# A change to a kernel

A Trainium2 kernel in raw Bass. Each change is traced through the code before it is run; then its result is given, and at the end why.

## The inputs

From the reference program:

~~~python
D_MODEL = 1024
BATCH = 1
SEQ = 256
DEPTH = 4
N_MIXERS = 3
N_FOX_LAYERS = (DEPTH + 2) // 3
N_HGRN_LAYERS = (DEPTH + 1) // 3
N_CONV_LAYERS = DEPTH // 3
FOX_HEADS = 16
FOX_HEAD_DIM = D_MODEL // FOX_HEADS
FOX_BLOCK = 128
FOX_IN_WIDTH = 3 * D_MODEL + FOX_HEADS
FORGET_BIAS_INIT = 1.0
HGRN_EXPAND = 128
HGRN_HEADS = D_MODEL // HGRN_EXPAND
HGRN_KEY_DIM = HGRN_EXPAND
HGRN_VAL_DIM = D_MODEL // HGRN_HEADS
HGRN_KEY_WIDTH = HGRN_HEADS * HGRN_KEY_DIM
HGRN_VAL_WIDTH = HGRN_HEADS * HGRN_VAL_DIM
HGRN_IN_WIDTH = 2 * HGRN_KEY_WIDTH + 2 * HGRN_VAL_WIDTH
HGRN_CHUNK = 64
CONV_WIDTH = 3
N_GROUPS = 4
EXPERTS_PER_GROUP = 8
N_EXPERTS = N_GROUPS * EXPERTS_PER_GROUP
TOP_K = 2
EXPERT_DIM = 256
DEEPNORM_ALPHA = (2 * DEPTH) ** 0.25
DEEPNORM_BETA = (8 * DEPTH) ** -0.25
LN_EPS = 1e-5
RMS_EPS = 1e-6
kernel_name = 'hybrid_fox_hgrn2_shortconv_hmoe_deepnorm'
_drawn_inputs = setup_inputs
def setup_inputs(seed: int = 0) -> dict:
    key = jax.random.key(seed)
    ks = jax.random.split(key, 22)
    d = D_MODEL
    return {
        'x': _normal(ks[0], (BATCH, SEQ, d), 1.0),
        'ln_mix_g': 1.0 + _normal(ks[1], (DEPTH, d), 0.02),
        'ln_mix_b': _normal(ks[2], (DEPTH, d), 0.02),
        'ln_ffn_g': 1.0 + _normal(ks[3], (DEPTH, d), 0.02),
        'ln_ffn_b': _normal(ks[4], (DEPTH, d), 0.02),
        'fox_w_in': _normal(ks[5], (N_FOX_LAYERS, d, FOX_IN_WIDTH), d ** -0.5),
        'fox_b_f': FORGET_BIAS_INIT + _normal(ks[6], (N_FOX_LAYERS, FOX_HEADS), 0.1),
        'fox_w_out': _normal(ks[7], (N_FOX_LAYERS, d, d), d ** -0.5 * DEEPNORM_BETA),
        'hgrn_w_in': _normal(ks[8], (N_HGRN_LAYERS, d, HGRN_IN_WIDTH), d ** -0.5),
        'hgrn_lb_logits': _normal(ks[9], (DEPTH, HGRN_KEY_WIDTH), 0.1),
        'hgrn_norm_g': 1.0 + _normal(ks[10], (N_HGRN_LAYERS, HGRN_VAL_DIM), 0.02),
        'hgrn_w_out': _normal(ks[11], (N_HGRN_LAYERS, HGRN_VAL_WIDTH, d), HGRN_VAL_WIDTH ** -0.5 * DEEPNORM_BETA),
        'conv_w_in': _normal(ks[12], (N_CONV_LAYERS, d, 3 * d), d ** -0.5),
        'conv_w': _normal(ks[13], (N_CONV_LAYERS, CONV_WIDTH, d), CONV_WIDTH ** -0.5),
        'conv_w_out': _normal(ks[14], (N_CONV_LAYERS, d, d), d ** -0.5 * DEEPNORM_BETA),
        'moe_w_group': _normal(ks[15], (DEPTH, d, N_GROUPS), d ** -0.5),
        'moe_b_group': _normal(ks[16], (DEPTH, N_GROUPS), 0.01),
        'moe_w_expert': _normal(ks[17], (DEPTH, d, N_EXPERTS), d ** -0.5),
        'moe_b_expert': _normal(ks[18], (DEPTH, N_EXPERTS), 0.01),
        'moe_w_gate': _normal(ks[19], (DEPTH, N_EXPERTS, d, EXPERT_DIM), d ** -0.5),
        'moe_w_up': _normal(ks[20], (DEPTH, N_EXPERTS, d, EXPERT_DIM), d ** -0.5),
        'moe_w_down': _normal(ks[21], (DEPTH, N_EXPERTS, EXPERT_DIM, d), EXPERT_DIM ** -0.5 * DEEPNORM_BETA),
    }
def setup_inputs(seed=0):
    import zlib
    import numpy as np
    out = dict(_drawn_inputs(seed))
    spreads = {}
    factors = {'fox_b_f': 3.877,
     'hgrn_lb_logits': 6.402,
     'hgrn_norm_g': 7.12,
     'moe_b_group': 8.0,
     'moe_b_expert': 8.0}
    for name, (base, spread) in spreads.items():
        noise = np.random.default_rng([zlib.crc32(name.encode()), seed]).standard_normal(out[name].shape)
        drawn = base * np.exp(spread * noise) if base else spread * noise
        out[name] = __import__('jax').numpy.asarray(drawn.astype(out[name].dtype))
    for name, factor in factors.items():
        out[name] = (out[name] * factor).astype(out[name].dtype)
    return out
~~~

## The kernel

This version passes the check below. Parts that the changes do not touch are left out, as marked.

~~~python
import math
from contextlib import ExitStack
import numpy as np
import concourse.bass as bass
from concourse import mybir
F32 = mybir.dt.float32
I32 = mybir.dt.int32
ACT = mybir.ActivationFunctionType
ALU = mybir.AluOpType
AX = mybir.AxisListType.X
P = 128
D = 1024
KD = D // P
T = 256
TC = T // P
DEPTH = 4
HEADS, HD = 16, 64
HH, HK = 8, 128
CW = 3
NG, EG = 4, 8
NE = NG * EG
ED = 256
FC = ED // P
HB = 512
NH = D // HB
LN_EPS, RMS_EPS = 1e-5, 1e-6
ALPHA = float((2 * DEPTH) ** 0.25)
BIG = 1e30
QE = 4
W = P // QE
NQ = NE // QE
NW = T // W
GU = 4
QU = GU + FC
UNIT = 4096
RING = 6
assert QU % RING == 0
EARLY = 3
# ... lines 39 to 41 left out
FREE = 1
KINDS = [layer % 3 for layer in range(DEPTH)]
IN_UNITS = {0: 6, 1: 8, 2: 6}
# ... lines 45 to 47 left out
MOE_BASE = [MIX_BASE[l] + MIX_UNITS[KINDS[l]] for l in range(DEPTH)]
LEVELS = [64, 32, 16, 8, 4, 2, 1]
NL = len(LEVELS) + 1
def constants():
# ... lines 52 to 70 left out
    at, n = {}, 0
    for name, a in parts.items():
        at[name] = (n, n + a.shape[1])
# ... lines 74 to 76 left out
EARLY_AT = 6160
# ... lines 78 to 81 left out
        self.of = {"A": 0, "V": 0}
        self.user, self.before = {}, {}
# ... lines 84 to 88 left out
        self.before[key] = self.user.get(bank)
        self.user[bank] = key
    def mark(self, name, banks):
        self.before[name] = [self.user[b] for b in banks if b in self.user]
def plan():
# ... lines 94 to 103 left out
    for l in range(DEPTH):
        kind = KINDS[l]
# ... lines 106 to 167 left out
def build(nc, a, out):
    with ExitStack() as ctx:
        def sb(name, shape, dt=F32):
            return ctx.enter_context(nc.sbuf_tensor(name, shape, dt))
        def sem(name):
            return ctx.enter_context(nc.semaphore(name))
# ... lines 174 to 178 left out
        work = sb("work", [P, EARLY_AT + EARLY * UNIT])
        extra = work[:, O_AT + TC * D:]
        small = sb("small", [P, 512])
# ... lines 182 to 185 left out
        psum = ctx.enter_context(nc.psum_tensor("psum", [P, 8, HB], F32))
# ... lines 187 to 189 left out
        alpha_i, causal, iota, rev = (table(n) for n in ("alpha", "causal", "iota", "rev"))
        spans = table("spans")
        masks = const[:, CONST_AT["masks"][0]:CONST_AT["ident"][1]]
        def region(t, at, shape):
            n = int(np.prod(shape))
            v = t[:, at:at + n]
            if len(shape) == 1:
                return v
            names = "abcd"[:len(shape)]
            spec = f"p ({' '.join(names)}) -> p {' '.join(names)}"
            return v.rearrange(spec, **{k: s for k, s in zip(names[:-1], shape[:-1])})
        qa = region(work, 0, [HEADS, T])
        ka = region(work, 4096, [HEADS, T])
        v_sb = region(work, 8192, [TC, D])
        o_sb = region(work, O_AT, [TC, D])
        cum = region(work, O_AT, [2, T])
        lf = region(work, O_AT + 512, [TC, HEADS])
        lf_t = region(work, O_AT + 544, [TC, HEADS])
        lf_z = region(work, O_AT + 576, [TC, HEADS])
        wf = region(work, 5504, [KD, HEADS])
        bf = region(work, 5632, [HEADS])
        sm = region(extra, 0, [3, 384])
        pT = region(extra, 1152, [2, 384])
        psums = region(extra, 1920, [HEADS, TC])
        nmax = region(extra, 1952, [3, TC])
        rsum = region(extra, 1958, [2, TC])
        qT = region(work, 0, [HH, T])
        kT = region(work, 2048, [HH, T])
        fg = region(work, 4096, [TC, D])
        i_sb = region(work, 6144, [TC, D])
        sg_sb = region(work, 8192, [TC, D])
        lbs = region(work, O_AT, [2, D])
        lb_diag = region(work, 6144, [2, KD, P])
        qk = region(extra, 0, [2, TC, NL, P])
# ... lines 224 to 235 left out
        sel = region(work, 2048, [2, TC, P])
        selg = region(work, 2560, [2, TC, P])
        silu_g = region(work, 3072, [ED])
        h_sb = region(work, 3328, [ED])
        hT = region(work, 3584, [FC + TC, P])
        y_sb = region(work, 4096, [D])
        stats = region(small, 0, [TC, 2, 6])
        mv = region(small, 24, [TC, 2])
        ve = region(small, 28, [TC])
        lnv = region(small, 30, [TC])
        rstd = region(small, 32, [TC])
        nt = region(small, 34, [TC])
# ... lines 248 to 261 stand in the diff
        den = region(small, 230, [TC])
        w1 = region(small, 232, [TC])
        w2 = region(small, 234, [TC])
        cmax = region(small, 236, [1])
        lb_in_sb = region(small, 240, [DEPTH, KD])
        lb_e = region(small, 272, [DEPTH, KD])
        lb_m = region(small, 304, [KD])
        lb_s = region(small, 312, [KD])
        lb_v = region(small, 320, [2, KD])
        picked = region(work, 5120, [TC, NE])
        gates = region(work, 5184, [TC, NE])
        rank = region(work, 5248, [TC, NE])
# ... lines 274 to 285 stand in the diff
        var_ready, seed_ready = sem("var_ready"), sem("seed_ready")
        ones_set = sem("ones_set")
        dve_step, act_step = sem("dve_step"), sem("act_step")
        lfz_ready, lfe_ready, lf_ready = sem("lfz_ready"), sem("lfe_ready"), sem("lf_ready")
        nmax_ready, p_ready = sem("nmax_ready"), sem("p_ready")
        fg_ready, log_ready = sem("fg_ready"), sem("log_ready")
        lbx_ready, lbe_ready, diag_ready = sem("lbx_ready"), sem("lbe_ready"), sem("diag_ready")
        sg_ready, qd_ready, kd_ready, sc_ready, ssq_ready, on_ready = (
            sem(n) for n in ("sg_ready", "qd_ready", "kd_ready", "sc_ready", "ssq_ready", "on_ready"))
        ssqe_ready, rms_seed = sem("ssqe_ready"), sem("rms_seed")
# ... lines 296 to 302 stand in the diff
        more_in = [sem(f"more_in{s}") for s in range(RING)]
        out_written = sem("out_written")
        def spare(sems):
            return FREE if sems is more else 0
        def filled(key):
            return bank_filled, FILLS.no[key]
        def drained(key):
            return drained_by[FILLS.drainer[key]], FILLS.count[key]
        def bank(key, n=HB, at=0):
            return psum[:, FILLS.bank[key], at:at + n]
        def landed(n):
            return unit_in[n % RING], 32 * (n // RING + 1)
        def slot(n):
            return ring[:, n % RING, :]
        def early_slot(u):
            return region(work, EARLY_AT + u * UNIT, [UNIT])
        def used(n):
            for l in range(DEPTH):
                if MOE_BASE[l] <= n < MOE_BASE[l] + NQ * QU - EARLY:
                    v = n - MOE_BASE[l]
                    return unit_used, NQ * QU * l + (v if v < FIRST_EARLY else v + EARLY) + 1
# ... lines 324 to 330 stand in the diff
                    return filled((name, l, 2 * (m % 2) + 1))
        def more_path(eng, l, runs, body):
            eng.wait_ge(most_ready, l + 1)
            over = eng.value_load(most[0:1, l:l + 1], min_val=0, max_val=1)
            with eng.If(over > 0):
                body(l, runs)
            return over + runs
        block = ctx.enter_context(nc.Block())
        @block.sync
        def _(sp):
            w_in = {0: a["fox_w_in"], 1: a["hgrn_w_in"], 2: a["conv_w_in"]}
            w_out = {0: a["fox_w_out"], 1: a["hgrn_w_out"], 2: a["conv_w_out"]}
            def mixer(l):
                kind, j = KINDS[l], KINDS[:l].count(KINDS[l])
                for m in range(MIX_UNITS[kind]):
                    n = MIX_BASE[l] + m
                    if m < IN_UNITS[kind]:
                        col = (HGRN_ORDER[m] if kind == 1 else m) * HB
                        src = w_in[kind][j].rearrange("(p k) c -> p k c", k=KD)[:, :, col:col + HB]
                    else:
                        col = (m - IN_UNITS[kind]) * HB
                        src = w_out[kind][j].rearrange("(k p) c -> p k c", p=P)[:, :, col:col + HB]
                    dst = slot(n).rearrange("p (k c) -> p k c", k=KD)
                    if n >= RING:
                        sp.wait_ge(*used(n - RING))
                    for g in range(2):
                        sp.dma_start(dst[:, 4 * g:4 * g + 4, :],
                                     src[:, 4 * g:4 * g + 4, :]).then_inc(unit_in[n % RING], 16)
            def quad_unit(l, e0, u, to, into):
                if u < GU:
                    dst = to.rearrange("p (t e k) -> p t e k", t=2, e=QE)
                    step = KD // GU * ED
                    for t, w in enumerate((a["moe_w_gate"], a["moe_w_up"])):
# ... lines 364 to 373 stand in the diff
                elif KINDS[l] == 0 and u < 2:
                    sp.wait_ge(*filled(("O", l, HEADS - 1) if u == 0 else ("oT", l, TC - 1, 1)))
                quad_unit(l, 0, FIRST_EARLY + u, early_slot(u), early_in[u])
            def experts(l):
                early_unit(l, EARLY - 1)
                for v in range(FIRST_EARLY + QU):
                    n = MOE_BASE[l] + v
                    if v == RING - NH:
                        for u in range(EARLY - 1):
                            early_unit(l, u)
                    sp.wait_ge(*used(n - RING))
# ... lines 385 to 388 left out
                with sp.Fori(2, NQ) as q:
                    for u in range(QU):
                        s = (MOE_BASE[l] + FIRST_EARLY + u) % RING
                        sp.wait_ge(unit_used, q * QU + (NQ * QU * l + u + 1 - RING))
                        quad_unit(l, q * QE, u, ring[:, s, :], unit_in[s])
            def experts_more(l, runs):
                sp.wait_ge(unit_used, NQ * QU * (l + 1))
                with sp.Fori(0, NW - 1) as w:
                    with sp.Fori(0, NQ) as q:
                        sp.wait_ge(more["unit_used"], runs * (MORE * QU) + w * (NQ * QU) + q * QU + FREE)
# ... lines 399 to 401 left out
            sp.dma_start(x[:], a["x"][0].rearrange("(c p) d -> p c d", p=P)).then_inc(x_in, 16)
            tables = CONST_AT["ident"][0]
            sp.dma_start(const[:, tables:], a["const"][:, tables:]).then_inc(const_in, 16)
            runs = 0
            for l in range(DEPTH):
# ... lines 407 to 409 left out
                sp.wait_ge(more["unit_used"], runs * (MORE * QU) + FREE)
            for c in range(TC):
                sp.wait_ge(x_ready, TC * (2 * DEPTH - 1) + c + 1)
                sp.dma_start(out[0, c * P:(c + 1) * P, :], x[:, c, :]).then_inc(out_written, 16)
            sp.wait_ge(out_written, 16 * TC)
        @block.gpsimd
        def _(pool):
            def small_loads():
                pool.dma_start(lb_in_sb, a["hgrn_lb_logits"].rearrange("r (p k) -> p r k", k=KD)).then_inc(lb_in, 16)
                pool.dma_start(b_router[:, :, 0:NG], a["moe_b_group"].partition_broadcast(P)).then_inc(b_in, 16)
                pool.dma_start(b_router[:, :, NG:], a["moe_b_expert"].partition_broadcast(P)).then_inc(b_in, 16)
# ... lines 421 to 430 left out
            for l in range(DEPTH):
                kind, j = KINDS[l], KINDS[:l].count(KINDS[l])
                if kind == 0:
                    pool.dma_start(wf, a["fox_w_in"][j].rearrange("(p k) c -> p k c", k=KD)[:, :, 3 * D:]).then_inc(wf_in, 16)
                    pool.dma_start(bf, a["fox_b_f"][j].partition_broadcast(P)).then_inc(wf_in, 16)
# ... lines 436 to 441 left out
                pool.dma_start(w_router[:, :, 0:NG], a["moe_w_group"][l].rearrange("(p k) c -> p k c", k=KD)).then_inc(w_r_in, 16)
                pool.dma_start(w_router[:, :, NG:], a["moe_w_expert"][l].rearrange("(p k) c -> p k c", k=KD)).then_inc(w_r_in, 16)
                if kind == 0:
# ... lines 445 to 449 left out
                    pool.dma_start(qa[65:66, :, :], cum[0:HEADS, 0:1, :]).then_inc(cum_in, 16)
                    pool.dma_start(ka[64:65, :, :], cum[0:HEADS, 1:2, :]).then_inc(cum_in, 16)
                elif kind == 1:
                    for h in range(HH):
# ... lines 454 to 459 left out
                        nc.gpsimd.tensor_tensor(e, e, kT[:, h, 0:P], ALU.mult).then_inc(kd_ready, 1)
# ... lines 461 to 464 left out
        def _(pe):
            for s in (first["hT_filled"], more["hT_filled"], more["unit_used"], more["combined"]):
                pe.sem_inc(s, FREE)
# ... lines 468 to 472 left out
            def transposes(key, parts):
                free(key)
                for i, t in enumerate(parts):
                    last = nc.tensor.transpose(bank(key, P, i * P), t, ident)
                last.then_inc(bank_filled, 1)
# ... lines 478 to 490 left out
            def weights_unit(l, n, name, m0):
                pe.wait_ge(*landed(n))
                w = slot(n).rearrange("p (k c) -> p k c", k=KD)
                for m in range(2):
                    key = (name, l, m0 + m)
                    free(key)
                    for s in range(2):
                        at = (2 * m + s) * P
                        for k in range(KD):
                            last = nc.tensor.matmul(bank(key, T, s * T), w[:, k, at:at + P], xT[:, k, :],
                                                    start=(k == 0), stop=(k == KD - 1))
                    last.then_inc(bank_filled, 1)
            def tokens_unit(l, n, name, h):
                pe.wait_ge(*landed(n))
                w = slot(n).rearrange("p (k c) -> p k c", k=KD)
                for c in range(TC):
                    key = (name, l, h, c)
                    free(key)
                    for k in range(KD):
                        last = nc.tensor.matmul(bank(key), xT[:, k, c * P:(c + 1) * P], w[:, k, :],
                                                start=(k == 0), stop=(k == KD - 1))
                    last.then_inc(bank_filled, 1)
            def residual(chunks=range(TC)):
                for c in chunks:
                    for h in range(NH):
                        nc.tensor.matmul(psum[:, 4 + NH * c + h, :], alpha_i, x[:, c, h * HB:(h + 1) * HB],
                                         start=True, stop=False, skip_group_check=True)
            def output_projection(l, lhs):
                for h in range(NH):
                    n = MOE_BASE[l] - NH + h
                    pe.wait_ge(*landed(n))
                    w = slot(n).rearrange("p (k c) -> p k c", k=KD)
                    for c in range(TC):
                        for k in range(KD):
                            last = nc.tensor.matmul(psum[:, 4 + NH * c + h, :], lhs[:, k, c * P:(c + 1) * P], w[:, k, :],
                                                    start=False, stop=(k == KD - 1), skip_group_check=True)
# ... lines 527 to 533 stand in the diff
                    for half in range(2):
                        transposes(("oT", l, c, half),
                                   [o_sb[:, c, (4 * half + i) * P:(4 * half + i + 1) * P] for i in range(4)])
            def attention(l, j):
                base = MIX_BASE[l]
                for m in range(2):
                    weights_unit(l, base + m, "q", 2 * m)
                key = ("f", l)
                free(key)
                pe.wait_ge(wf_in, 32 * (j + 1))
                for c in range(TC):
                    for k in range(KD):
                        last = nc.tensor.matmul(bank(key, HEADS, c * HEADS), xT[:, k, c * P:(c + 1) * P], wf[:, k, :],
                                                start=(k == 0), stop=(k == KD - 1))
                last.then_inc(bank_filled, 1)
# ... lines 549 to 564 left out
                for h in range(HEADS + 3):
# ... lines 566 to 571 left out
                    if 2 <= h < HEADS + 2:
# ... lines 573 to 575 left out
                        pe.wait_ge(p_ready, j * HEADS + g + 1)
                        for i in range(3):
                            last = nc.tensor.transpose(bank(key, P, i * P), sm[:, g % 3, i * P:(i + 1) * P], ident)
                        last.then_inc(bank_filled, 1)
# ... lines 580 to 589 left out
                o_transposes(l, lambda c: drained(("O", l, HEADS - 1)))
# ... lines 591 to 595 left out
            def hgrn(l):
# ... lines 597 to 620 left out
                for h in range(HH + 2):
                    if h < HH:
                        for c in range(TC):
                            for b in range(2):
# ... lines 625 to 627 left out
                                if b == 0 or c == 0:
                                    last = nc.tensor.matmul(bank(key), lfh, spans[:, b * HB:(b + 1) * HB], start=True, stop=True)
                                else:
                                    nc.tensor.matmul(bank(key, 3 * P), lfh, spans[:, HB:HB + 3 * P], start=True, stop=True)
                                    last = nc.tensor.matmul(bank(key, P, 3 * P), lfh, tri, start=True, stop=True)
                                last.then_inc(bank_filled, 1)
                    if 1 <= h <= HH:
# ... lines 635 to 641 left out
                        for c in range(TC):
                            for b in range(2):
                                key = ("sc", l, g, c, b)
                                free(key)
                                for i in range(4):
# ... lines 647 to 650 left out
                                    last = nc.tensor.matmul(bank(key, P, i * P), kk, qq, start=True, stop=True)
                                last.then_inc(bank_filled, 1)
# ... lines 653 to 678 left out
            def gather(sems, n, par, half):
                pe.wait_ge(sems["sel_ready"], n + 1)
                pe.wait_ge(sems["xw_ready"], n * 2 + (half + FREE))
                for i in range(4):
                    for c in range(TC):
                        xk = x[:, c, :].rearrange("p (m k) -> p k m", k=KD)[:, 4 * half + i, :]
                        last = nc.tensor.matmul(psum[:, 1, i * P:(i + 1) * P], xk, sel[:, par, c, :],
                                                start=(c == 0), stop=(c == TC - 1))
                last.then_inc(sems["gathered"], 1)
            def quad(sems, n, par, slots, ahead, last_quad):
                pe.wait_ge(sems["h_ready"], n + FREE)
                for u in range(GU):
                    if u % (GU // 2) == 0:
                        pe.wait_ge(sems["xw_ready"], n * 2 + (u // (GU // 2) + 1 + FREE))
                    pe.wait_ge(*slots[u][1])
                    w = slots[u][0].rearrange("p (t e k f) -> p e k t f", t=2, e=QE, f=ED)
                    for kk in range(KD // GU):
                        k = u * (KD // GU) + kk
                        for e in range(QE):
                            rows = slice(W * e, W * (e + 1))
                            last = nc.tensor.matmul(psum[rows, 0, :].rearrange("p (t f) -> p t f", t=2),
                                                    xw[:, par, k, rows], w[:, e, kk],
                                                    start=(k == 0), stop=(k == KD - 1))
                    last.then_inc(sems["unit_used"], 1)
                if ahead:
                    gather(sems, n + 1, 1 - par, 0)
                pe.wait_ge(sems["h_ready"], n + (1 + FREE))
                pe.wait_ge(sems["y1_ready"], n + FREE)
                for i in range(FC):
                    nc.tensor.transpose(psum[:, 3, i * P:(i + 1) * P], h_sb[:, i * P:(i + 1) * P], ident)
                for c in range(TC):
                    last = nc.tensor.transpose(psum[:, 3, (FC + c) * P:(FC + c + 1) * P], selg[:, par, c, :], ident)
                last.then_inc(sems["hT_filled"], 1)
                if ahead:
# ... lines 713 to 737 stand in the diff
                unit1 = MOE_BASE[l] + FIRST_EARLY
                def in_ring(at, i=None):
                    return [(slot(at + u), landed(at + u) if i is None else (landed(at + u)[0], i * 64 + landed(at + u)[1]))
                            for u in range(QU)]
                gather(first, l * NQ, 0, 0)
                gather(first, l * NQ, 0, 1)
                early = [(early_slot(u), (early_in[u], 32 * (l + 1))) for u in range(EARLY)]
                quad(first, l * NQ, 0, in_ring(MOE_BASE[l])[:FIRST_EARLY] + early, True, False)
                with pe.Fori(0, NQ // 2 - 1) as i:
                    for p in range(2):
                        quad(first, i * 2 + (l * NQ + 1 + p), 1 - p, in_ring(unit1 + p * QU, i), True, False)
                quad(first, l * NQ + NQ - 1, 1, in_ring(unit1 + (NQ - 2) * QU), False, True)
            def experts_more(l, runs):
                with pe.Fori(0, NW - 1) as w:
                    with pe.Fori(0, NQ) as q:
# ... lines 753 to 755 left out
                        at = [(MOE_BASE[l] + u) % RING for u in range(QU)]
# ... lines 757 to 759 left out
            for l in range(DEPTH):
# ... lines 761 to 768 left out
                for c in range(TC):
# ... lines 770 to 773 left out
                    for k in range(KD):
                        last = nc.tensor.matmul(bank(("logits", l), NG + NE, c * 64), xT[:, k, c * P:(c + 1) * P],
                                                w_router[:, k, :], start=(k == 0), stop=(k == KD - 1))
                    if c == TC - 1:
                        last.then_inc(bank_filled, 1)
# ... lines 779 to 786 left out
                nc.tensor.matmul(bank(key, NE, 2 * NE), ones, picked[:, 1, :], start=False, stop=True).then_inc(bank_filled, 1)
# ... lines 788 to 793 left out
        def _(act):
            steps = [0]
            def step(ins):
                steps[0] += 1
                ins.then_inc(act_step, 1)
                act.wait_ge(act_step, steps[0])
            def drain(key, dst, src, func=ACT.Copy, **kw):
                act.wait_ge(*filled(key))
                nc.scalar.activation(dst, src, func, **kw).then_inc(drained_by["A"], 1)
# ... lines 803 to 813 left out
            def inverse_roots(of, mid, to, ready, n, done):
                act.wait_ge(ready, n)
                step(nc.scalar.activation(mid, of, ACT.Ln))
                nc.scalar.activation(to, mid, ACT.Exp, scale=-0.5).then_inc(done, 1)
# ... lines 818 to 820 left out
            def attention(l, j):
# ... lines 822 to 825 left out
                for m in range(4):
                    key = ("q", l, m)
                    act.wait_ge(*filled(key))
                    for s in range(2):
                        ins = nc.scalar.activation(qa[0:HD, 4 * m + s:4 * m + s + 3:2, :],
# ... lines 831 to 839 left out
                for h in range(HEADS + 2):
                    if h >= 2:
                        drain(("PT", l, h - 2), pT[:, h % 2, :], bank(("PT", l, h - 2), 3 * P))
                    if h < HEADS:
                        act.wait_ge(nmax_ready, j * HEADS + h + 1)
                        for c in range(TC):
                            cols = slice(0, P) if c == 0 else slice(P, 3 * P)
                            e = sm[:, h % 3, cols]
                            ins = nc.scalar.activation(e, e, ACT.Exp, scale=-1.0,
# ... lines 849 to 851 left out
            def hgrn(l):
# ... lines 853 to 871 left out
                for h in range(HH + 2):
# ... lines 873 to 880 left out
                    if h >= 2:
# ... lines 882 to 884 left out
                        for c in range(TC):
                            ins = nc.scalar.activation(square[:, c, :], bank(("pv", l, g), P, c * P), ACT.Square,
# ... lines 887 to 890 left out
            def convolution(l):
                act.wait_ge(pad_set, 1)
                for name, to in (("b", bT), ("c", zT[:, :, CW - 1:PADT])):
                    for m in range(4):
                        drain((name, l, m), to[:, 2 * m:2 * m + 2, :], bank((name, l, m)).rearrange("p (m t) -> p m t", m=2))
# ... lines 896 to 899 left out
            def quad(sems, n, par, ahead):
                act.wait_ge(sems["unit_used"], n * QU + (GU + spare(sems)))
                nc.scalar.activation(silu_g, psum[:, 0, 0:ED], ACT.Silu).then_inc(sems["silu_ready"], 1)
# ... lines 903 to 905 left out
                act.wait_ge(sems["unit_used"], n * QU + (QU + spare(sems)))
                nc.scalar.activation(y_sb[:, HB:D], psum[:, 3, :], ACT.Copy).then_inc(sems["y1_ready"], 1)
# ... lines 908 to 922 left out
            for sems in (first, more):
                act.sem_inc(sems["xw_ready"], FREE)
                act.sem_inc(sems["y1_ready"], FREE)
# ... lines 926 to 930 left out
            for l in range(DEPTH):
# ... lines 932 to 939 left out
                act.wait_ge(dge_ready, l + 1)
                nc.scalar.activation(ege, dge, ACT.Exp).then_inc(ege_ready, 1)
# ... lines 942 to 947 left out
        def _(dve):
            v = nc.vector
            steps = [0]
            def step(ins):
                steps[0] += 1
                ins.then_inc(dve_step, 1)
                dve.wait_ge(dve_step, steps[0])
            def over(t, n):
                return t.unsqueeze(len(t.shape)).to_broadcast([*t.shape, n])
# ... lines 957 to 961 left out
                for c in range(TC):
                    key = ("oT", l, c, 1)
                    dve.wait_ge(*filled(key))
                    v.tensor_copy(xT[:, 4:8, c * P:(c + 1) * P],
                                  bank(key).rearrange("p (k t) -> p k t", k=4)).then_inc(drained_by["V"], 1)
            def refine(y, val, tmp):
                step(v.tensor_tensor(tmp, y, y, ALU.mult))
                step(v.tensor_tensor(tmp, tmp, val, ALU.mult))
                step(v.tensor_scalar(tmp, tmp, -0.5, 1.5, ALU.mult, ALU.add))
# ... lines 971 to 980 stand in the diff
                    for h in range(NH):
                        ins = v.scalar_tensor_tensor(out=x[:, c, h * HB:(h + 1) * HB], in0=z[h], scalar=mv[:, c, 0:1],
                                                     in1=affine[:, 0, h * HB:(h + 1) * HB], op0=ALU.subtract, op1=ALU.mult)
                    step(ins)
                    dve.wait_ge(seed_ready, TC * j + c + 1)
                    refine(rstd[:, c:c + 1], ve[:, c:c + 1], nt[:, c:c + 1])
                    v.scalar_tensor_tensor(out=x[:, c, :], in0=x[:, c, :], scalar=rstd[:, c:c + 1], in1=affine[:, 1, :],
                                           op0=ALU.mult, op1=ALU.add).then_inc(x_ready, 1)
            def attention(l, j):
# ... lines 990 to 992 left out
                v.tensor_tensor(lf_z, bank(key, TC * HEADS).rearrange("p (c h) -> p c h", c=TC),
                                bf.unsqueeze(1).to_broadcast([P, TC, HEADS]), ALU.add).then_inc(drained_by["V"], 1)
# ... lines 995 to 998 left out
                v.tensor_tensor(lf, lf, lf_t, ALU.subtract).then_inc(lf_ready, 1)
                for m in range(4):
                    key = ("k", l, m)
                    dve.wait_ge(*filled(key))
                    for s in range(2):
                        ins = v.tensor_copy(ka[0:HD, 4 * m + s:4 * m + s + 3:2, :],
                                            psum[HD * s:HD * (s + 1), FILLS.bank[key], :].rearrange("p (m t) -> p m t", m=2))
                    ins.then_inc(drained_by["V"], 1)
# ... lines 1007 to 1010 left out
                v.tensor_scalar(cum[0:HEADS, 1, :], c16, -1.0, None, ALU.mult).then_inc(drained_by["V"], 1)
                if l == 0:
                    lower_bounds()
                for h in range(HEADS + 3):
                    if h < HEADS:
# ... lines 1016 to 1020 left out
                        v.tensor_tensor(s, causal, bank(key, 3 * P), ALU.subtract).then_inc(drained_by["V"], 1)
                        dve.wait_ge(*drained(key))
                        v.tensor_reduce(nmax[:, h % 3, 0:1], s[:, 0:P], AX, ALU.min)
                        v.tensor_reduce(nmax[:, h % 3, 1:2], s[:, P:3 * P], AX, ALU.min).then_inc(nmax_ready, 1)
                    if h >= 3:
                        g = h - 3
                        key = ("O", l, g)
                        dve.wait_ge(p_ready, j * HEADS + g + 1)
                        step(v.reciprocal(rsum[:, g % 2, :], psums[:, g, :]))
                        dve.wait_ge(*filled(key))
                        for c in range(TC):
                            ins = v.tensor_scalar(o_sb[:, c, g * HD:(g + 1) * HD], bank(key, HD, c * P + (g % 2) * HD),
                                                  rsum[:, g % 2, c:c + 1], None, ALU.mult)
                        ins.then_inc(drained_by["V"], 1)
                o_drains(l)
            def lower_bounds():
# ... lines 1037 to 1039 left out
                v.tensor_tensor(lb_e, lb_in_sb, lb_m.unsqueeze(1).to_broadcast([P, DEPTH, KD]),
                                ALU.subtract).then_inc(lbx_ready, 1)
# ... lines 1042 to 1047 left out
            def hgrn(l):
                for s in range(2):
                    v.tensor_tensor(lb_diag[:, s].rearrange("p k m -> p (k m)").rearrange("p (m k) -> p m k", k=KD),
                                    over(ident, KD), lb_v[:, s, :].unsqueeze(1).to_broadcast([P, P, KD]),
                                    ALU.mult).then_inc(diag_ready, 1)
# ... lines 1053 to 1059 left out
                for h in range(NH):
                    for c in range(TC):
                        g = sg_sb[:, c, h * HB:(h + 1) * HB].rearrange("p (h v) -> p h v", v=HK)
                        dve.wait_ge(*drained(("g", l, h, c)))
                        v.tensor_tensor(g, g, norm_g.unsqueeze(1).to_broadcast([P, 4, HK]), ALU.mult).then_inc(sg_ready, 1)
                dve.wait_ge(sg_ready, 4)
                for h in range(HH + 2):
                    if h < HH:
# ... lines 1068 to 1073 left out
                        v.tensor_tensor(e, e, qT[:, h, P:T], ALU.mult).then_inc(qd_ready, 1)
                    if 1 <= h <= HH:
                        g = h - 1
                        for c in range(TC):
                            dve.wait_ge(sc_ready, TC * g + c)
                            for b in range(2):
                                key = ("sc", l, g, c, b)
                                dve.wait_ge(*filled(key))
                                v.tensor_tensor(masked[:, 4 * b:4 * b + 4, :], bank(key).rearrange("p (i t) -> p i t", i=4),
                                                masks.rearrange("p (i t) -> p i t", i=NL)[:, 4 * b:4 * b + 4, :],
                                                ALU.mult).then_inc(drained_by["V"], 1)
# ... lines 1085 to 1087 left out
                    if h >= 2:
# ... lines 1089 to 1093 left out
                        v.tensor_tensor(o_sb[:, :, cols], bank(key, T).rearrange("p (c v) -> p c v", c=TC),
                                        sg_sb[:, :, cols], ALU.mult).then_inc(drained_by["V"], 1)
                dve.wait_ge(*drained(key))
                v.tensor_scalar(ssq, ssq, 1.0 / HK, RMS_EPS, ALU.mult, ALU.add).then_inc(ssqe_ready, 1)
# ... lines 1098 to 1100 left out
                for c in range(TC):
                    o = o_sb[:, c, :].rearrange("p (h v) -> p h v", v=HK)
                    v.tensor_tensor(o, o, over(rms[:, c, :], HK), ALU.mult).then_inc(on_ready, 1)
                o_drains(l)
            def convolution(l):
                dve.wait_ge(taps_in, 16 * CW)
                dve.wait_ge(pad_set, 1)
                for m in range(4):
# ... lines 1109 to 1112 left out
                    v.tensor_tensor(zT[:, two, CW - 1:PADT], bank(key).rearrange("p (m t) -> p m t", m=2),
                                    zT[:, two, CW - 1:PADT],
                                    ALU.mult).then_inc(drained_by["V"], 1)
                    dve.wait_ge(*drained(key))
                    for w in range(CW):
                        for k in (2 * m, 2 * m + 1):
                            z, tap = zT[:, k, w:w + T], taps[:, w, k:k + 1]
                            if w == 0:
                                ins = v.tensor_scalar(yT[:, k, :], z, tap, None, ALU.mult)
                            else:
                                ins = v.scalar_tensor_tensor(out=yT[:, k, :], in0=z, scalar=tap, in1=yT[:, k, :],
# ... lines 1124 to 1137 stand in the diff
                key = ("logits", l)
                if l == 0:
                    dve.wait_ge(b_in, 32)
                dve.wait_ge(*filled(key))
# ... lines 1142 to 1161 stand in the diff
                step(v.reciprocal(w1, den))
                step(v.tensor_tensor(w2, w1, ege[:, :, NG], ALU.mult))
                v.tensor_tensor(a1, a1, over(w1, NE), ALU.mult)
                step(v.tensor_tensor(a2, a2, over(w2, NE), ALU.mult))
                step(v.tensor_tensor(gates, a1, a2, ALU.add))
                key = ("rank", l)
                dve.wait_ge(*filled(key))
                step(v.tensor_reduce(cmax, bank(key, NE, 2 * NE), AX, ALU.max))
                v.tensor_scalar(most[:, l:l + 1], cmax, float(WINDOW_LIMIT), None, ALU.is_gt).then_inc(most_ready, 1)
                v.scalar_tensor_tensor(out=rank, in0=bank(key, TC * NE).rearrange("p (c e) -> p c e", c=TC), scalar=1.0,
                                       in1=picked, op0=ALU.add, op1=ALU.mult).then_inc(drained_by["V"], 1)
                dve.wait_ge(*drained(key))
                step(v.tensor_scalar(rank, rank, -1.0, None, ALU.add))
            def select(sems, n, e0, par):
                if sems is first:
                    dve.wait_ge(sems["hT_filled"], n + (FREE - 1))
                s = sel[:, par].rearrange("p c (e w) -> p c e w", e=QE)
                g = selg[:, par].rearrange("p c (e w) -> p c e w", e=QE)
                v.tensor_tensor(s, over(rank[:, :, bass.ds(e0, QE)], W),
                                iota.unsqueeze(1).unsqueeze(1).to_broadcast([P, TC, QE, W]),
                                ALU.is_equal).then_inc(sems["sel_made"], 1)
                dve.wait_ge(sems["sel_made"], n + 1)
                v.tensor_tensor(g, s, over(gates[:, :, bass.ds(e0, QE)], W), ALU.mult).then_inc(sems["sel_ready"], 1)
            def quad(sems, n, ahead):
                if ahead:
                    ahead()
                dve.wait_ge(sems["silu_ready"], n + 1)
# ... lines 1189 to 1195 stand in the diff
                select(first, n0, 0, 0)
                with dve.Fori(0, NQ // 2 - 1) as i:
                    for par in range(2):
                        quad(first, i * 2 + (n0 + par),
                             lambda: select(first, i * 2 + (n0 + par + 1), i * (2 * QE) + (par + 1) * QE, 1 - par))
                for par in range(2):
                    q = NQ - 2 + par
                    quad(first, n0 + q, (lambda: select(first, n0 + q + 1, (q + 1) * QE, 1 - par)) if par == 0 else None)
            def experts_more(l, runs):
                dve.wait_ge(z_ready, TC * (2 * l + 2))
                with dve.Fori(0, NW - 1) as w:
                    v.tensor_scalar(rank, rank, float(-W), None, ALU.add).then_inc(more["shifted"], 1)
                    with dve.Fori(0, NQ) as q:
                        n = runs * MORE + w * NQ + q
                        dve.wait_ge(more["shifted"], runs * (NW - 1) + w + 1)
                        dve.wait_ge(more["combined"], n + FREE)
                        select(more, n, q * QE, 0)
                        quad(more, n, None)
            for sems in (first, more):
                dve.sem_inc(sems["h_ready"], FREE)
                dve.sem_inc(sems["y0_ready"], FREE)
            x_drains(-1)
            runs = 0
            for l in range(DEPTH):
# ... lines 1220 to 1230 left out
                dve.wait_ge(more["combined"], runs * MORE + FREE)
# ... lines 1232 to 1248 left out
~~~

## The check

Each version is built for the chip and then run in the instruction-level simulator with its race detector on. The run must end, and the outputs must be finite and agree with the reference within bounds. A version can fail by a data race, a semaphore race, a deadlock, NaN or inf, wrong values, a read of memory that it has not written, or a refusal by the build. The simulator fills memory that was never written with NaN and refuses most reads of bytes that still belong to an earlier tile. The race detector takes semaphore waits and drains, with what follows from them, as order. Queue order serves between TensorE's matmuls and transposes, except in the row-tile case below; on another engine it does not order a compute instruction's write after an earlier compute instruction's read, whatever the distance. It also counts as data races, when nothing orders them, two engines on one PSUM bank and 32-partition quadrant, reads included; two matmuls from different row tiles of one tiling mode into one bank and quadrant; and two Pool instructions in which different Q7 cores both read or both write the same 16 partitions, the cores being counted from each operand's start partition. A wait on an engine's compute instruction covers its earlier compute instructions. Most reads of SBUF or PSUM bytes last written under another tensor's name are refused, padding included.

## Change 1, to the kernel above

~~~diff
--- before.py
+++ after.py
@@ -248,14 +248,11 @@
         lg = region(small, 40, [TC, NG + NE])
         gm = region(small, 112, [TC])
         eq = region(small, 114, [TC, EG])
-        vv = region(small, 130, [TC, EG])
+        vm4 = region(small, 130, [TC, NG])
         vm = region(small, 146, [TC])
         og = region(small, 148, [TC, NG])
-        ig = region(small, 156, [TC, EG])
-        o1 = region(small, 172, [TC, EG])
-        o2 = region(small, 188, [TC, EG])
-        m1 = region(small, 204, [TC])
-        m2 = region(small, 206, [TC])
+        m1 = region(small, 156, [TC, NG])
+        m2 = region(small, 164, [TC, NG])
         dge = region(small, 208, [TC, NG + 1])
         ege = region(small, 218, [TC, NG + 1])
         gsum = region(small, 228, [TC])
@@ -274,12 +271,13 @@
         a1 = region(work, 5312, [TC, NE])
         a2 = region(work, 5376, [TC, NE])
         le = region(work, 5440, [TC, NE])
+        ranks = region(work, 5504, [TC, NE])
         const_in, x_in, b_in, w_r_in, wf_in, taps_in, lb_in, cum_in, norm_in = (
             sem(n) for n in ("const_in", "x_in", "b_in", "w_r_in", "wf_in", "taps_in", "lb_in", "cum_in", "norm_in"))
         affine_in, tables_in = sem("affine_in"), sem("tables_in")
         early_in = [sem(f"early_in{s}") for s in range(EARLY)]
         unit_in = [sem(f"unit_in{s}") for s in range(RING)]
-        unit_used, out_half0 = sem("unit_used"), sem("out_half0")
+        unit_used, half_ready = sem("unit_used"), sem("half_ready")
         bank_filled = sem("bank_filled")
         drained_by = {"A": sem("drained_act"), "V": sem("drained_dve")}
         x_ready, z_ready = sem("x_ready"), sem("z_ready")
@@ -296,7 +294,7 @@
         pad_set, y_conv = sem("pad_set"), sem("y_conv")
         dge_ready, ege_ready, picked_ready, most_ready = (sem(n) for n in ("dge_ready", "ege_ready", "picked_ready", "most_ready"))
         MOE = ("sel_ready", "gathered", "xw_ready", "silu_ready", "h_ready", "hT_filled", "hT_ready",
-               "y_filled", "y0_ready", "y1_ready", "sel_made")
+               "y0_ready", "y1_ready", "sel_made")
         first = {n: sem(f"{n}_1") for n in MOE}
         more = {n: sem(f"{n}_n") for n in MOE + ("combined", "shifted")}
         first["unit_used"], more["unit_used"] = unit_used, sem("unit_used_n")
@@ -324,7 +322,7 @@
                 if MIX_BASE[l] <= n < MOE_BASE[l]:
                     m, kind = n - MIX_BASE[l], KINDS[l]
                     if m >= IN_UNITS[kind]:
-                        return (out_half0, l + 1) if m == IN_UNITS[kind] else (z_ready, TC * (2 * l + 1))
+                        return (half_ready, 2 * l + 1) if m == IN_UNITS[kind] else (z_ready, TC * (2 * l + 1))
                     name = {0: "qqkkvv", 1: "ffqqiigg", 2: "bbcchh"}[kind][m]
                     if name in "vig" or (kind == 1 and name == "f"):
                         return filled((("fg" if name == "f" else name), l, m % 2, TC - 1))
@@ -364,10 +362,10 @@
                         src = w[l, bass.ds(e0, QE)].rearrange("e (p k) f -> p e (k f)", p=P)
                         sp.dma_start(dst[:, t], src[:, :, u * step:(u + 1) * step]).then_inc(into, 16)
                 else:
-                    dst = to.rearrange("p (e c) -> p e c", e=QE)
+                    dst = to.rearrange("p (e j c) -> p e j c", e=QE, j=FC)
                     for g in (1, 0):
-                        src = a["moe_w_down"][l, bass.ds(e0 + 2 * g, 2)].rearrange("e (j p) c -> p j e c", p=P)
-                        sp.dma_start(dst[:, 2 * g:2 * g + 2], src[:, u - GU]).then_inc(into, 16)
+                        src = a["moe_w_down"][l, bass.ds(e0 + 2 * g, 2)].rearrange("e (j p) c -> p e j c", p=P)
+                        sp.dma_start(dst[:, 2 * g:2 * g + 2], src[:, :, :, (u - GU) * HB:(u - GU + 1) * HB]).then_inc(into, 16)
             def early_unit(l, u):
                 if KINDS[l] == 1:
                     sp.wait_ge(*filled(("oT", l, TC - 1, 1)))
@@ -527,7 +525,7 @@
                         if h == NH - 1:
                             last.then_inc(z_ready, 1)
                     if h == 0:
-                        last.then_inc(out_half0, 1)
+                        last.then_inc(half_ready, 1)
             def o_transposes(l, ready):
                 for c in range(TC):
                     pe.wait_ge(*ready(c))
@@ -713,25 +711,23 @@
                     gather(sems, n + 1, 1 - par, 1)
                 pe.wait_ge(sems["hT_ready"], n + 1)
                 pe.wait_ge(sems["y0_ready"], n + FREE)
-                for j in range(FC):
-                    pe.wait_ge(*slots[GU + j][1])
-                    w = slots[GU + j][0].rearrange("p (e c) -> p e c", e=QE)
-                    for h in range(NH):
+                for h in range(NH):
+                    pe.wait_ge(*slots[GU + h][1])
+                    w = slots[GU + h][0].rearrange("p (e j c) -> p e j c", e=QE, j=FC)
+                    for j in range(FC):
                         for e in range(QE):
                             rows = slice(W * e, W * (e + 1))
-                            last = nc.tensor.matmul(psum[rows, 2 + h, :], hT[:, j, rows], w[:, e, h * HB:(h + 1) * HB],
+                            last = nc.tensor.matmul(psum[rows, 2 + h, :], hT[:, j, rows], w[:, e, j],
                                                     start=(j == 0), stop=(j == FC - 1))
-                        if h == 0 and j == FC - 1:
-                            last.then_inc(sems["y_filled"], 1)
                     last.then_inc(sems["unit_used"], 1)
-                pe.wait_ge(sems["y0_ready"], n + (1 + FREE))
-                pe.wait_ge(sems["y1_ready"], n + (1 + FREE))
-                for c in range(TC):
-                    for h in range(NH):
+                    pe.wait_ge(sems[("y0_ready", "y1_ready")[h]], n + (1 + FREE))
+                    for c in range(TC):
                         last = nc.tensor.matmul(psum[:, 4 + NH * c + h, :], hT[:, FC + c, :], y_sb[:, h * HB:(h + 1) * HB],
                                                 start=False, stop=last_quad, skip_group_check=True)
-                    if last_quad and sems is first:
-                        last.then_inc(z_ready, 1)
+                        if last_quad and sems is first and h == NH - 1:
+                            last.then_inc(z_ready, 1)
+                    if last_quad and sems is first and h == 0:
+                        last.then_inc(half_ready, 1)
                 if sems is more:
                     last.then_inc(more["combined"], 1)
             def experts(l):
@@ -971,10 +967,12 @@
                 step(v.tensor_tensor(y, y, tmp, ALU.mult))
             def norm(j):
                 dve.wait_ge(affine_in, 32 * (j + 1))
+                dve.wait_ge(half_ready, j + 1)
+                for c in range(TC):
+                    v.bn_stats(stats[:, c, 0, :], psum[:, 4 + NH * c, :])
                 for c in range(TC):
                     dve.wait_ge(z_ready, TC * j + c + 1)
                     z = [psum[:, 4 + NH * c + h, :] for h in range(NH)]
-                    v.bn_stats(stats[:, c, 0, :], z[0])
                     step(v.bn_stats(stats[:, c, 1, :], z[1]))
                     step(v.bn_aggr(mv[:, c, :], stats[:, c, :, :]))
                     v.tensor_scalar(ve[:, c:c + 1], mv[:, c, 1:2], LN_EPS, None, ALU.add).then_inc(var_ready, 1)
@@ -1124,14 +1122,21 @@
                                                              op0=ALU.mult, op1=ALU.add)
                         step(ins)
                     v.tensor_tensor(yT[:, two, :], yT[:, two, :], bT[:, two, :], ALU.mult).then_inc(y_conv, 1)
-            def first_best(of, n, onehot):
-                step(v.tensor_reduce(gm, of, AX, ALU.max))
-                step(v.tensor_tensor(eq[:, :, 0:n], of, over(gm, n), ALU.is_equal))
-                step(v.tensor_tensor(vv[:, :, 0:n], eq[:, :, 0:n], rev[:, 0:n].unsqueeze(1).to_broadcast([P, TC, n]), ALU.mult))
-                step(v.tensor_reduce(vm, vv[:, :, 0:n], AX, ALU.max))
-                step(v.tensor_tensor(onehot, vv[:, :, 0:n], over(vm, n), ALU.is_equal))
-            def both(group, expert):
-                return over(group, EG), expert.unsqueeze(2).to_broadcast([P, TC, NG, EG])
+            def first_best(*searches):
+                for part in range(5):
+                    for of, n, largest, at, ranks, onehot in searches:
+                        if part == 0:
+                            ins = v.tensor_reduce(largest, of, AX, ALU.max)
+                        elif part == 1:
+                            ins = v.tensor_tensor(ranks, of, over(largest, n), ALU.is_equal)
+                        elif part == 2:
+                            back = rev[:, 0:n].unsqueeze(1).unsqueeze(1).to_broadcast([P, TC, of.shape[2], n])
+                            ins = v.tensor_tensor(ranks, ranks, back, ALU.mult)
+                        elif part == 3:
+                            ins = v.tensor_reduce(at, ranks, AX, ALU.max)
+                        else:
+                            ins = v.tensor_tensor(onehot, ranks, over(at, n), ALU.is_equal)
+                    step(ins)
             def grouped(t):
                 return t.rearrange("p c (g e) -> p c g e", g=NG)
             def router(l):
@@ -1142,20 +1147,18 @@
                 v.tensor_tensor(lg, bank(key, P).rearrange("p (c e) -> p c e", c=TC)[:, :, 0:NG + NE],
                                 b_router[:, l, :].unsqueeze(1).to_broadcast([P, TC, NG + NE]), ALU.add).then_inc(drained_by["V"], 1)
                 dve.wait_ge(*drained(key))
-                first_best(lg[:, :, 0:NG], NG, og)
-                step(v.tensor_tensor(dge[:, :, 0:NG], lg[:, :, 0:NG], over(gm, NG), ALU.subtract))
-                step(v.tensor_tensor(grouped(le), grouped(lg[:, :, NG:]), over(og, EG), ALU.mult))
-                step(v.tensor_reduce(ig, grouped(le).rearrange("p c g e -> p c e g"), AX, ALU.add))
-                first_best(ig, EG, o1)
-                step(v.tensor_copy(m1, gm))
-                step(v.scalar_tensor_tensor(out=ig, in0=o1, scalar=-BIG, in1=ig, op0=ALU.mult, op1=ALU.add))
-                first_best(ig, EG, o2)
-                v.tensor_tensor(dge[:, :, NG], gm, m1, ALU.subtract).then_inc(dge_ready, 1)
-                for t, o in ((a1, o1), (a2, o2)):
-                    g, e = both(og, o)
-                    ins = v.tensor_tensor(grouped(t), g, e, ALU.mult)
-                step(ins)
+                le4 = grouped(lg[:, :, NG:])
+                first_best((lg[:, :, 0:NG].unsqueeze(2), NG, gm.unsqueeze(2), vm.unsqueeze(2), eq[:, :, 0:NG].unsqueeze(2), og.unsqueeze(2)),
+                           (le4, EG, m1, vm4, grouped(ranks), grouped(a1)))
+                v.tensor_tensor(dge[:, :, 0:NG], lg[:, :, 0:NG], over(gm, NG), ALU.subtract)
+                step(v.scalar_tensor_tensor(out=grouped(le), in0=grouped(a1), scalar=-BIG, in1=le4, op0=ALU.mult, op1=ALU.add))
+                first_best((grouped(le), EG, m2, vm4, grouped(ranks), grouped(a2)))
+                v.tensor_tensor(m2, m2, m1, ALU.subtract)
+                v.tensor_tensor(grouped(a1), grouped(a1), over(og, EG), ALU.mult)
+                step(v.tensor_tensor(grouped(a2), grouped(a2), over(og, EG), ALU.mult))
                 v.tensor_tensor(picked, a1, a2, ALU.add).then_inc(picked_ready, 1)
+                step(v.tensor_tensor(m2, m2, og, ALU.mult))
+                v.tensor_reduce(dge[:, :, NG], m2, AX, ALU.add).then_inc(dge_ready, 1)
                 dve.wait_ge(ege_ready, l + 1)
                 step(v.tensor_reduce(gsum, ege[:, :, 0:NG], AX, ALU.add))
                 step(v.scalar_tensor_tensor(out=den, in0=ege[:, :, NG], scalar=1.0, in1=gsum, op0=ALU.add, op1=ALU.mult))
@@ -1189,7 +1192,7 @@
                 v.tensor_tensor(h_sb, silu_g, psum[:, 0, ED:2 * ED], ALU.mult).then_inc(sems["h_ready"], 1)
                 dve.wait_ge(sems["hT_filled"], n + (1 + FREE))
                 v.tensor_copy(hT, psum[:, 3, :].rearrange("p (i s) -> p i s", i=FC + TC)).then_inc(sems["hT_ready"], 1)
-                dve.wait_ge(sems["y_filled"], n + 1)
+                dve.wait_ge(sems["unit_used"], n * QU + (GU + 1 + spare(sems)))
                 v.tensor_copy(y_sb[:, 0:HB], psum[:, 2, :]).then_inc(sems["y0_ready"], 1)
             def experts(l):
                 n0 = l * NQ
~~~

### Trace

1. Hunks in order.
- `small`: `vv`, `ig`, `o1`, `o2` go; `vm4` 130–138, `m1` 156–164 and `m2` 164–172 come.
- `work`: new `ranks` at 5504, [2, 32].
- Semaphores: `out_half0` becomes `half_ready`; `y_filled` is dropped.
- `used`: a mixer output unit waits on `half_ready` at 2l+1.
- `quad_unit`: a down unit now holds one output half, both j.
- `output_projection`: increments `half_ready`.
- PE `quad`: loop order becomes h then j; the combine for each half (banks 4+2c+h) sits inside.
- `norm`: `bn_stats` of banks 4 and 6 moves ahead of `z_ready`.
- `first_best` and `router` are rewritten over `a1`, `a2`, `le`, `ranks`.
- DVE `quad` waits on `unit_used` in place of `y_filled`.

2. `small`. `vm` is 146–148 and `og` is 148–156; `m1`, `m2` end at 172, below `dge` at 208. `vm4` ends at 138. The printed regions do not overlap.

3. `ranks`. It spans 5504 + 64 = 5568. `le` is 5440–5504, so it does not touch that. But `wf = region(work, 5504, [KD, HEADS])` spans 5504–5632, so all 64 columns of `ranks` lie inside `wf`. Who writes each? DVE writes `ranks` in parts 1 and 2 of `first_best`, at every layer. Pool's DMA writes `wf` at layers 0 and 3 (KINDS = 0, 1, 2, 0). PE reads `wf` in `attention`.

4. Layer 0. PE's "f" matmuls read `wf` after `wf_in` 32, and increment `bank_filled`. DVE's `lf_z` addition reads that bank for the key `("f", l)`, and the router comes much later. The layer-0 load is ordered before the layer-0 `ranks` write. No fault there.

5. Layer 3. The load stands at the head of Pool's iteration: `if kind == 0: pool.dma_start(wf, ...)`, with no wait between the loop head and it. Its order therefore comes from whatever Pool waited on in iteration 2. That iteration's tail, lines 461–463, is left out, as are 436–441. Does a wait for the end of router 2 precede it? Printed evidence on the layout: the old MoE scratch ended at exactly 5504 (`le`), `wf` began there, `bf` is 5632–5648, and `EARLY_AT` is 6160. That puts `wf` and `bf` in the gap between router scratch and the early expert slots. A load meant to run after layer 2's MoE would not need that gap. In attention the same bytes become `ka` (4096–8192), after the "f" matmuls.

6. What waits could iteration 2 contain? `norm` needs `affine_in` at 32·(j+1), two DMAs per norm, through one `affine` buffer. The load for norm 5 (layer 2's FFN) must follow norm 4's reads, hence a wait on `x_ready` near 10, and must be issued before norm 5 completes. The load for norm 6 may come only after norm 5, and in iteration 3 it would fall in 436–441, after `wf`. On that reading the layer-3 `wf` DMA is released by norm 4, immediately before `router(2)` on DVE. The hidden lines could hold a later wait, and this is not settled by print.

7. Follow that order. DVE completes norm 4; Pool issues the `wf` DMA, 128 floats per partition. DVE does `x_drains`, then the logits addition, then `first_best` writing `ranks` 5504–5568. DVE waits on `filled(("logits", 2))`, `drained`, and `dve_step`; none is `wf_in`, which only PE is printed waiting on, at `32 * (j + 1)` in layer 3. So the DMA write and the DVE write of the same bytes have no edge. If the DMA lands first, `wf` is also corrupted. The old router never touched 5504 and above, so that placement was safe before.

8. DMA of down units. dst `[p, 2, 2, 512]` and src `[p, 2, 2, 512]` agree. The e stride 262144 is twice the j stride 131072. Each unit holds 4·2·512 = 4096 floats. PE reads `w[:, e, j]` as 512 columns of half h. Consistent; row f = j·128+p matches `hT[:, j]`.

9. PE `quad`, n = 0, first. Gate units bring `unit_used` to 4. h = 0 writes bank 2, `unit_used` 5. DVE waits on 0·6+4+1 = 5, copies bank 2, `y0_ready` reaches 2 counting FREE; PE waits on exactly n+2. h = 1 writes bank 3, `unit_used` 6; ACT waits on 6, `y1_ready` 2. No cycle. For the last quad, n = 7 in layer 0, DVE waits on 47 and ACT on 48. `more` adds `spare` = 1 as ACT does. Bank 3 is overwritten only after `hT_ready`. `y_sb` halves are rewritten after the next quad's `unit_used`, which covers the combine; `hT` after its `hT_filled`, also later.

10. `half_ready`. Projection gives 2l+1 and the last quad gives 2l+2; `norm(j)` wants j+1. At j = 0 that is 1, at j = 7 it is 8. During the early `bn_stats` of banks 4 and 6, PE is writing 5 and 7, and in the last quad bank 3 too. The overflow pass accumulates into 4–7 later, but DVE waits `more["combined"]` before the FFN norm. `step(bn_stats(... 1))` covers the earlier statistics. Closed.

11. Router arithmetic. `of` is [P,2,1,4] and [P,2,4,8]; `largest` is [P,2,1] or [P,2,4], expanded by `over` to match. Each part ends in `step(ins)`, whose wait covers the earlier search too. The second search masks a1 with -BIG. `m2 - m1`, masked by `og` and summed, gives the old difference. `a1`'s later in-place multiply follows the `step` on `m2`, which covers the read for `picked`. `dge` is written before `dge_ready`, and the old `ege` was awaited. All operands are SBUF, one quadrant start.

12. Weighing. The pipeline, statistics and routing changes hold. The new operand `ranks` lies entirely on `wf`, whose layer-3 load has no printed wait and whose placement indicates it is prefetched during layer 2's MoE. The forecast is an unordered pair: Pool's DMA write of `wf` against DVE's `ranks` accesses in `router(2)`. The residual doubt is the left-out Pool lines, which could hold a wait past that router.

Verdict before the run: it fails with a data race (chance of passing: 22 in 100).

### Result

The version failed with a data race.

~~~text
RaceCondition: Single-core race (core 0)
WRITE(work) without proper synchronization with prior op WRITE(work) that updates wf_in to 48, but this WRITE only waited on wf_in >= 32. The prior op is SDMA packets on SWDGE queue 0 (qPoolDynamic) engines 0,1,2,3,4,5,6,7,8,9,10,11,12,13,14,15 (#29 on engine 0).
Prior Instruction I-1045 :  PL DMACopy out=[dt.float32@work_set+5504:[[18448, 128], [16, 8], [1, 16]]] in=[dt.float32@in_fox_w_in_set+3165184:[[3088, 1024], [1, 1], [1, 16]]] queue=qPoolDynamic mode=Copy oob_is_err=True cce_op=AluOpType.bypass single_packet=False ant_dge_precooked=False  update:S[wf_in]+=16
Current Instruction I-7693 : DVE TensorTensor out=[dt.float32@work_set+5504:[[18448, 128], [1, 64]]] in=[dt.float32@small_set+44:[[512, 128], [36, 2], [1, 32]], dt.float32@small_set+156:[[512, 128], [1, 8], [0, 8]]] op=AluOpType.is_equal  update:S[dve_step]++1
~~~

## Trying a fix

Step 7 found this: I-1045 is Pool's layer-3 `wf` load raising `wf_in` to 48; I-7693 is DVE's `is_equal` into `ranks`, both at 5504. `ranks` needs 64 columns outside prefetched data; `picked` is exactly that size and is written only after the searches.

~~~diff
--- before.py
+++ after.py
@@ -272,5 +272,5 @@
         a2 = region(work, 5376, [TC, NE])
         le = region(work, 5440, [TC, NE])
-        ranks = region(work, 5504, [TC, NE])
+        ranks = picked
         const_in, x_in, b_in, w_r_in, wf_in, taps_in, lb_in, cum_in, norm_in = (
             sem(n) for n in ("const_in", "x_in", "b_in", "w_r_in", "wf_in", "taps_in", "lb_in", "cum_in", "norm_in"))
~~~

The searches leave `wf` alone. PE's earlier reads of `picked` finish before DVE's wait on `filled(("rank", l))`, and `step` closes the last read of `ranks` before the sum overwrites it. No cross-engine wait stood between the searches and that sum, so its old ordering also serves the scratch writes. The layout does not grow. A second fault in the reordered pipeline or the early statistics remains possible, but their printed counts close. Chance of passing: 87 in 100.

The patched version passed the check.

The run confirms that the searches can use `picked` as scratch; it was not run on a chip. The patch cures the fault: the router no longer writes in `wf`, and no wait was added. DVE still writes these columns in `attention`, where they belong to `ka`. It gives up only separate scratch, so every search must finish before the sum fills `picked`. Moving `wf` and `bf` up towards `EARLY_AT` is another place to mend, if left-out regions leave that room free.

## Why change 1 failed

The rule behind the message: a DMA and an engine that write the same bytes need an order. Usually either the engine's write follows the full count of the DMA's semaphore, by its own wait or through another engine's, or the DMA is issued only after the write is complete. Here neither held. The Trainium skill's page "DMA: Bandwidth & Descriptors" likewise makes the completion semaphore the ordering that a kernel author has. Before the change `le` ended exactly where `wf` begins, so the router never reached the load's destination and needed no such order.

A chip could be harmed too: PE's layer-3 `wf` operand could hold router values in those columns.

The trace in hindsight. The forecast was right, and for the real cause. Step 3 found the overlap and step 7 the missing edge; step 4 rightly cleared layer 0. Step 9's counts hold. Steps 5 and 6 rested on left-out Pool lines and guessed the release by norm 4; the message confirms a layer-3 load unordered with a router write, but not that exact release. The trace named no second fault, and the patched version's pass supports its closures of the down units, `half_ready` and routing.

To carry over. When a change adds a scratch region to a hand-laid buffer, compare its column range with every other region, and for each overlap find what orders the accesses to the two regions. Where one is a DMA destination, that includes every load into it, prefetches for a later layer too.
